# A change to a kernel

A Trainium2 kernel in raw Bass. Each change is traced through the code before it is run; then its result is given, and at the end why.

## The inputs

From the reference program:

~~~python
D_MODEL = 1024
BATCH = 1
SEQ = 512
DEPTH = 1
HEAD_DIM = 64
ATTN_HEADS = 8
ATTN_WIDTH = ATTN_HEADS * HEAD_DIM
ROPE_DIM = HEAD_DIM // 4
ROPE_THETA = 500000.0
DILATED_PATTERNS = ((128, 1), (512, 4), (2048, 16))
HG_HEADS = 4
HG_EXPAND = 128
HG_VDIM = 128
HG_KDIM = HG_HEADS * HG_EXPAND
HG_WIDTH = HG_HEADS * HG_VDIM
HG_CHUNK = 64
MIX_WIDTH = ATTN_WIDTH + HG_WIDTH
IN_SIZES = (ATTN_WIDTH, ATTN_WIDTH, ATTN_WIDTH, HG_KDIM, HG_KDIM, HG_WIDTH, HG_WIDTH)
IN_COLS = sum(IN_SIZES)
D_FF = 2816
EPS = 1e-6
NEG_INF = -1e30
DEPTH_2 = 2
N_HEADS = 8
N_KV = 2
HPG = N_HEADS // N_KV
ATTN_W = N_HEADS * HEAD_DIM
KV_W = N_KV * HEAD_DIM
CONV_CH = D_MODEL - ATTN_W
CONV_W = 3
D_MIX = ATTN_W + CONV_CH
CMP_BLOCK = 32
CMP_STRIDE = 16
CMP_HIDDEN = 256
SEL_BLOCK = 64
SEL_TOPN = 16
WINDOW = 512
WIN_QBLOCK = 128
SEL_QCHUNK = 64
N_EXPERTS = 8
TOP_K = 2
D_FF_EXPERT = 1408
N_DENSE = (DEPTH_2 + 1) // 2
N_MOE = DEPTH_2 // 2
ALPHA = (2 * DEPTH_2) ** 0.25
LN_EPS = 1e-5
def setup_inputs(seed=0):
    out = dict(first_inputs(seed))
    for name, value in second_inputs(seed + 1).items():
        if name != "x":
            out[name + "_2"] = value
    return out
def setup_inputs(seed=0):
    import zlib
    import numpy as np
    out = dict(_drawn_inputs(seed))
    spreads = {}
    factors = {'ffn1_norm': 3.188,
     'q_norm': 8.0,
     'k_norm': 8.0,
     'hg_out_norm': 4.497,
     'ffn2_norm': 5.525,
     'cmp_pos_2': 5.023,
     'cmp_b1_2': 8.0,
     'cmp_b2_2': 8.0}
    for name, (base, spread) in spreads.items():
        noise = np.random.default_rng([zlib.crc32(name.encode()), seed]).standard_normal(out[name].shape)
        drawn = base * np.exp(spread * noise) if base else spread * noise
        out[name] = jnp.asarray(drawn.astype(out[name].dtype))
    for name, factor in factors.items():
        out[name] = (out[name] * factor).astype(out[name].dtype)
    return out
~~~

## The kernel

This version passes the check below. Parts that the changes do not touch are left out, as marked.

~~~python
from contextlib import ExitStack
import numpy as np
import concourse.bass as bass
from concourse import mybir
F32 = mybir.dt.float32
F32R = mybir.dt.float32r
I32 = mybir.dt.int32
U32 = mybir.dt.uint32
ALU = mybir.AluOpType
ACT = mybir.ActivationFunctionType
AX = mybir.AxisListType
P = 128
S = 512
NT = S // P
D = 1024
KD = D // P
FF = 2816 // P
FF_PARTS = (12, 10)
HD = 64
HEADS = 8
SCALE = float(HD) ** -0.5
EPS = 1e-6
# ... lines 23 to 28 stand in the diff
ALPHA = 4.0 ** 0.25
NE = 8
FE = 1408 // P
CAP = 160
# ... lines 33 to 35 left out
EXTRA = (2 * S - NE) // CAP
PLAN = 16
NPAD = NCMP + 1
# ... lines 39 to 41 left out
DEALT = (20,) + (7,) * 8 + (8,) * 16 + (9,) * 4
WIN = 4 * NCMP
TILE = P * P // P
UPS = 12
# ... lines 46 to 52 stand in the diff
NCONST = 6 * P
def vector_columns():
    at, col = 0, {}
    names = [("ffn1_norm", 8), ("mix_norm", 8), ("ffn2_norm", 8), ("q_norm", 1), ("k_norm", 1),
# ... lines 57 to 65 left out
def stream_plan():
# ... lines 67 to 71 left out
        for part, n in enumerate(FF_PARTS):
# ... lines 73 to 82 left out
    for l in (1, 2):
        stage(f"in{l}", [ITEM] * 4)
        stage(f"tok{l}", [KD * 280])
# ... lines 86 to 91 left out
def build(nc, t, out):
    sizes, first = stream_plan()
    with ExitStack() as ctx:
        def sb(name, shape, dt=F32, on=ctx):
            return on.enter_context(nc.sbuf_tensor(name, shape, dt))
        def sem(name):
            return ctx.enter_context(nc.semaphore(name))
# ... lines 99 to 167 left out
        with ExitStack() as moe:
# ... lines 169 to 171 left out
            xtok = sb("xtok", [P, NT, D], on=moe)
            raw_m = sb("raw_m", [P, RAWS, 2 * D], on=moe)
            wmh = sb("wmh", [P, SPLITS, 2 * D], F32R, on=moe)
            wml = sb("wml", [P, SPLITS, 2 * D], F32R, on=moe)
            lastrow = sb("lastrow", [P, 2 * D], on=moe)
            xrow = sb("xrow", [P, D], on=moe)
            xrow_t = sb("xrow_t", [TAIL, D], on=moe)
# ... lines 179 to 185 left out
            y_rows = sb("y_rows", [P, D], on=moe)
            y_tail = sb("y_tail", [P, 256], on=moe)
# ... lines 188 to 200 left out
            nxt = sb("nxt", [P, 3, 2], on=moe)
            cur = sb("cur", [P, 2], on=moe)
            over = sb("over", [1, 4, (BLOCKS - 1) * NE], on=moe)
            match = sb("match", [1, 2, EXTRA, (BLOCKS - 1) * NE], on=moe)
# ... lines 205 to 210 stand in the diff
        def vec(name):
            at, n = VCOL[name]
            return vecs[:, at:at + n]
        raw_loaded = [sem("raw_loaded0"), sem("raw_loaded1")]
        hi_ready, lo_ready, item_done, evac_done = (sem(n) for n in ("hi_ready", "lo_ready", "item_done", "evac_done"))
        consts_loaded, vecs_loaded, stored = sem("consts_loaded"), sem("vecs_loaded"), sem("stored")
        x_loaded = [sem(f"x_loaded{i}") for i in range(KD)]
        raw_first, hi_first, lo_first = sem("raw_first"), sem("hi_first"), sem("lo_first")
        r_sq, r_sum, r_stat, r_rstd, r_turned, u_ready = (sem(n) for n in (
            "r_sq", "r_sum", "r_stat", "r_rstd", "r_turned", "u_ready"))
        silu_ready, gated_ready, hidden_hi, hidden_lo = (sem(n) for n in ("silu_ready", "gated_ready", "hidden_hi", "hidden_lo"))
        x_hi, x_lo = sem("x_hi"), sem("x_lo")
        act_chain, dve_chain = sem("act_chain"), sem("dve_chain")
        n_sum, n_sq, n_stat, n_rstd, n_out, n_mean, n_ctr, n_bias = (sem(n) for n in (
# ... lines 225 to 233 left out
        splits = ["ffn1", "mix", "mixed0", "ffn2", "ln_in", "mixed1", "ln1_0", "ln2_0", "mixed2", "tok"]
# ... lines 235 to 253 left out
        b_scores, b_max, b_exp, b_probs, b_turned, b_copied, b_pv = (sem(n) for n in (
            "b_scores", "b_max", "b_exp", "b_probs", "b_turned", "b_copied", "b_pv"))
        q_sq, q_stat, q_rstd, q_normed, q_turned, q_done = (sem(n) for n in (
            "q_sq", "q_stat", "q_rstd", "q_normed", "q_turned", "q_done"))
        tables1 = sem("tables1")
        g_act, g_dve = sem("g_act"), sem("g_dve")
        h_att, h_masked, h_turned, h_ktok, h_upd, h_state, h_out, h_sq, h_stat, h_rstd, h_rec = (sem(n) for n in (
# ... lines 261 to 268 left out
        x_free, qk_hi, qk_lo, p_half, p_evac, h_hi, h_lo = (sem(n) for n in (
# ... lines 270 to 273 left out
        def flat(ap):
            return ap.rearrange("p a s -> p (a s)")
# ... lines 276 to 283 left out
        def pe_block1_mixer(pe):
# ... lines 285 to 312 left out
            def updates(h):
# ... lines 314 to 316 left out
                for c in range(NCHUNK - 1):
                    rows = slice((c % 2) * CHUNK, (c % 2) * CHUNK + CHUNK)
# ... lines 319 to 342 left out
            def dense_tok(n, tt, i):
                k = (i + 4) % KD
                cols, tok = slice(k * 256, (k + 1) * 256), slice(tt * P, (tt + 1) * P)
# ... lines 346 to 385 left out
            def scores(s):
# ... lines 387 to 391 left out
                for product in range(3):
                    for g in range(2):
                        rows, at, q, k = spread(c, g, i)
# ... lines 395 to 475 left out
        def act_gates(act, step):
            if step == 0:
# ... lines 478 to 480 left out
                nc.scalar.activation(flat(hf), flat(hf), ACT.Sigmoid).then_inc(g_act, 1)
                act.preload_act_table_set(LN_EXP)
            if step == 1:
                act.wait_ge(g_dve, 3)
                nc.scalar.activation(flat(hf), flat(hf), ACT.Ln).then_inc(g_act, 1)
# ... lines 486 to 493 left out
            if step == 4:
                act.wait_ge(evac_done, first["inh"] + 6)
                nc.scalar.activation(flat(hg), flat(hg), ACT.Silu).then_inc(g_act, 1)
                act.preload_act_table_set(LN_EXP)
        def dve_gates(dve, chain, step):
            if step == 0:
# ... lines 500 to 502 left out
                nc.vector.tensor_tensor(lbv[:, 2], lb[:, 4:8], lbv[:, 0], ALU.subtract).then_inc(g_dve, 1)
# ... lines 504 to 524 left out
            if step == 2:
# ... lines 526 to 529 left out
                nc.vector.tensor_tensor(to, gc[:, :, :, CHUNK - 1:CHUNK].to_broadcast([P, 2, 2 * NCHUNK, CHUNK]), gc,
                                        ALU.subtract).then_inc(g_dve, 1)
# ... lines 532 to 535 left out
        def act_block1_mixer(act, chain):
# ... lines 537 to 549 left out
            def keys(h):
# ... lines 551 to 553 left out
                nc.scalar.copy(flat(ktok), ps[:, 3]).then_inc(h_ktok, 1)
# ... lines 555 to 568 left out
            def hold(c):
# ... lines 570 to 576 left out
                nc.scalar.copy(flat(xh[:, held(c)]), flat(pqk[:, 2 * c:2 * c + 2])).then_inc(qk_hi, 1)
# ... lines 578 to 628 left out
        def dve_block1_mixer(dve, chain):
# ... lines 630 to 667 left out
            def finish(h):
# ... lines 669 to 675 left out
                nc.vector.tensor_tensor(recurrent(wl, h), hn[:, 2], recurrent(wh, h).bitcast(F32), ALU.subtract).then_inc(h_lo, 1)
            def hold(c):
                dve.wait_ge(qk_hi, c + 1)
                nc.vector.tensor_tensor(flat(xl[:, held(c)]), flat(pqk[:, 2 * c:2 * c + 2]), flat(xh[:, held(c)]).bitcast(F32),
                                        ALU.subtract).then_inc(qk_lo, 1)
# ... lines 681 to 724 left out
            def out_lo(c):
                dve.wait_ge(x_hi, MIX0 + c + 1)
                nc.vector.tensor_tensor(xl[:, c], ps[:, 6 + c % 2], xh[:, c].bitcast(F32), ALU.subtract).then_inc(x_lo, 1)
# ... lines 728 to 744 left out
        q_hi, d_window, d_hi, d_lo = (sem(n) for n in ("q_hi", "d_window", "d_hi", "d_lo"))
        d_hidden, d_gelu, d_small, d_keys, d_chain = (sem(n) for n in ("d_hidden", "d_gelu", "d_small", "d_keys", "d_chain"))
        c_scores, c_shifted, c_exp, c_probs, c_turned, c_copied = (sem(n) for n in (
            "c_scores", "c_shifted", "c_exp", "c_probs", "c_turned", "c_copied"))
        v_half, v_u, v_gated, v_conv, gates_ready, tables2 = (sem(n) for n in (
            "v_half", "v_u", "v_gated", "v_conv", "gates_ready", "tables2"))
        o_done, o_hi, o_lo = sem("o_done"), sem("o_hi"), sem("o_lo")
# ... lines 752 to 768 left out
        def pe_mixer(pe, l, mixed_early):
# ... lines 770 to 818 left out
            for i in range(NT):
                for c in range(4):
                    for part, src in enumerate((qh, ql)):
                        for g in range(2):
                            rows, at = slice(g * HD, g * HD + HD), (i % 2) * 256 + c * 2 * NPAD
# ... lines 824 to 826 left out
            def scores(s):
# ... lines 828 to 833 left out
                for product in range(3):
                    for g in range(2):
                        rows = slice(g * HD, g * HD + HD)
# ... lines 837 to 894 left out
        def act_mixer(act, chain, l):
# ... lines 896 to 898 left out
            for j in range(4):
# ... lines 900 to 908 left out
                else:
                    act.wait_ge(item_done, n + 1)
                    dst = qh[:, 2 * j - 2:2 * j] if j < 3 else kh[:]
                    nc.scalar.copy(flat(dst), flat(ps[:, in_bank(l + 1, j):in_bank(l + 1, j) + 2])).then_inc(q_hi, 1)
# ... lines 913 to 984 left out
        def dve_mixer(dve, chain, l):
# ... lines 986 to 989 left out
            for j in range(4):
# ... lines 991 to 996 left out
                if j == 0:
# ... lines 998 to 1000 left out
                    for kv in range(2):
# ... lines 1002 to 1004 left out
                        for g in range(2):
                            src = ps[g * HD:(g + 1) * HD, in_bank(l + 1, 0) + kv].rearrange("p (m c r) -> p c m r", c=8, r=2)
                            for par in range(2):
                                rows = slice(par * HD, par * HD + HD)
# ... lines 1009 to 1017 left out
                        if kv:
                            dve.sem_inc(evac_done, 1)
                        hi, lo = windows(kv)[:, :, 0], windows(kv)[:, :, 1]
                        nc.vector.tensor_tensor(lo, wnf.rearrange("p c g n -> p c (g n)"), hi.bitcast(F32),
                                                ALU.subtract).then_inc(d_lo, 1)
                else:
                    hi, lo = (qh[:, 2 * j - 2:2 * j], ql[:, 2 * j - 2:2 * j]) if j < 3 else (kh[:], kl[:])
                    dve.wait_ge(q_hi, 3 * l + j)
                    nc.vector.tensor_tensor(flat(lo), flat(ps[:, in_bank(l + 1, j):in_bank(l + 1, j) + 2]), flat(hi).bitcast(F32),
                                            ALU.subtract).then_inc(evac_done, 1)
# ... lines 1028 to 1033 left out
            for j in range(4):
# ... lines 1035 to 1037 left out
                if j % 2 == 0:
                    dve.sem_inc(evac_done, 1)
# ... lines 1040 to 1049 left out
                dve.sem_inc(d_hidden, 1)
# ... lines 1051 to 1068 left out
            def conv_out(q):
# ... lines 1070 to 1077 left out
                dve.sem_inc(v_conv, 1)
            half_split(nb + 1, 0)
            dve.wait_ge(d_small, l + 1)
            for g in range(2):
                rows = slice(g * HD, g * HD + HD)
# ... lines 1083 to 1090 left out
            nc.vector.tensor_tensor(kcs[:, NPAD:2 * NPAD], kcf[:], kcs[:, 0:NPAD].bitcast(F32), ALU.subtract).then_inc(d_keys, 1)
# ... lines 1092 to 1094 left out
            for g in range(2):
# ... lines 1096 to 1105 left out
                nc.vector.tensor_tensor(rows16, rows16, cst[:, g, 0].unsqueeze(2).to_broadcast([P, 16, NPAD]),
                                        ALU.subtract).then_inc(c_shifted, 1)
# ... lines 1108 to 1141 left out
            def out_lo(t):
# ... lines 1143 to 1145 left out
                nc.vector.tensor_tensor(ql[:, :, cols], ps[:, 6 + t % 2].rearrange("p (c q) -> p c q", c=4),
                                        qh[:, :, cols].bitcast(F32), ALU.subtract).then_inc(o_lo, 1)
            for s in range(STEPS + 4):
# ... lines 1149 to 1170 left out
                for c in range(4):
                    if s == chunk_end(8 + c) + 3:
                        dve.wait_ge(x_hi, base + c + 1)
                        nc.vector.tensor_tensor(conv_part(wl, c), cy[:, c], conv_part(wh, c).bitcast(F32), ALU.subtract).then_inc(x_lo, 1)
        def cs_flat(g):
            return cs[:, g].rearrange("p i c n -> p (i c n)")
        m_turned, m_rows, m_logits, m_logits_out, m_folded, m_pair, m_pair_exp, m_picked, m_ranks, m_list = (sem(n) for n in (
            "m_turned", "m_rows", "m_logits", "m_logits_out", "m_folded", "m_pair", "m_pair_exp", "m_picked", "m_ranks", "m_list"))
        tables3, rows_stored = sem("tables3"), sem("rows_stored")
        e_raw = [sem(f"e_raw{i}") for i in range(RAWS)]
        e_hi, e_lo, e_done, e_pick, e_index, e_gidx, e_gather, e_xturn, e_xhi, e_xlo, e_xtail = (sem(n) for n in (
            "e_hi", "e_lo", "e_done", "e_pick", "e_index", "e_gidx", "e_gather", "e_xturn", "e_xhi", "e_xlo", "e_xtail"))
# ... lines 1183 to 1191 stand in the diff
        for name, width in MTAB:
            tab[name] = mtab[:, at:at + width]
            at += width
        iota, upper, ones, iota8, fold = (tab[n] for n in ("iota", "upper", "ones", "iota8", "fold"))
        router = tab["router"].rearrange("p (k e) -> p k e", e=32)
        rows_dram = nc.dram_tensor("token_rows", [S, D], F32, kind="Internal").ap()
        y_dram = nc.dram_tensor("expert_rows", [2 * S + CAP + 8, D], F32, kind="Internal").ap()
        y_quarters = y_dram.rearrange("r (g c) -> (r g) c", g=4)
# ... lines 1200 to 1203 left out
        def moe_size(n):
            n %= NI
            return 8 * up_size(n // 2) if n < UPS else D * min(2, FE - 2 * (n - UPS))
        def sp_moe(sp):
            def load(expert, n):
                src = t["moe"][bass.ds(expert * NI + n, 1) if not isinstance(expert, int) else slice(expert * NI + n, expert * NI + n + 1)]
                sp.dma_start(raw_m[:, n % RAWS, 0:moe_size(n)],
                             src.rearrange("o p c -> (o p) c")[:, 0:moe_size(n)]).then_inc(e_raw[n % RAWS], 16)
            sp.wait_ge(evac_done, len(sizes))
            for n in range(RAWS):
                load(0, n)
            sp.dma_start(lastrow[:], t["lastrow"].to_broadcast([P, 2 * D])).then_inc(lastrow_loaded, 16)
            for tt in range(NT):
                sp.wait_ge(m_rows, 2 * tt + 2)
                sp.dma_start(rows_dram[tt * P:(tt + 1) * P], xtok[:, tt]).then_inc(rows_stored, 16)
# ... lines 1219 to 1224 stand in the diff
                expert = sp.value_load(plan[0:1, 1, bass.ds(q + 1, 1)], min_val=0, max_val=NE - 1)
# ... lines 1226 to 1240 stand in the diff
            sp.wait_ge(stored, 16 * NT)
        def pool_moe(pool):
            def gather():
# ... lines 1244 to 1259 stand in the diff
                pool.sem_inc(e_ready, 1)
                pool.indirect_dma_start(y_dram, bass.IndirectOffsetOnAxis(ap=sidx[:, 0:1], axis=0), y_rows[:], None).then_inc(e_scatter, 16)
# ... lines 1262 to 1267 stand in the diff
                g = k % 4
                pe.wait_ge(n_bias, KD * LN["ln1_1"] + k + 1)
                mm = nc.tensor.matmul(ps[32 * g:32 * g + 32, 4], router[:, k], xT[:, k], start=(k < 4), stop=(k >= 4))
            mm.then_inc(m_logits, 1)
            def turn_rows(b):
# ... lines 1273 to 1275 left out
                for kk in range(4):
                    mm = nc.tensor.transpose(ps[:, b % 4, kk * P:(kk + 1) * P], xT[:, 4 * kh + kk, tt * P:(tt + 1) * P], ident)
# ... lines 1278 to 1301 left out
            def turn_x(p, part):
                pe.wait_ge(e_gather, p * 32 + 32)
                for k in range(4):
                    mm = nc.tensor.transpose(ps[:, part, k * P:(k + 1) * P],
                                             xrow[:, (4 * part + k) * P:(4 * part + k + 1) * P], ident)
                if part:
                    for k in range(KD):
                        mm = nc.tensor.transpose(ps[:, 2, k * TAIL:(k + 1) * TAIL], xrow_t[:, k * P:(k + 1) * P],
                                                 ident[0:TAIL, 0:TAIL])
                mm.then_inc(e_xturn, 1)
            index(0)
            turn_x(0, 0)
# ... lines 1314 to 1320 stand in the diff
                    grp, half = n // 2, n % 2
                    w, j = up_size(grp), grp // 2
                    if n == 0:
                        pe.wait_ge(e_xtail, p + 1)
                    loaded(n)
                    if half == 0 and grp >= 2:
                        pe.wait_ge(e_glu, p * 6 + (grp - 1))
                    if n == 2:
                        pe.wait_ge(e_y_act, p + 1)
                    for k in range(4):
                        both = raw_m[:, n % RAWS, 2 * w * k:2 * w * (k + 1)].rearrange("p (b c) -> p b c", b=2)
                        for g in range(ways(j)):
                            mm = nc.tensor.matmul(ps[32 * g:32 * g + 32, 2 + grp % 2, 0:P], xg_tail[:, 4 * half + k],
                                                  both[:, :, HD * g:HD * (g + 1)], start=(half == 0 and k == 0),
                                                  stop=(half == 1 and k == 3))
                    return mm
                def up_full(n):
                    grp, half = n // 2, n % 2
# ... lines 1339 to 1341 left out
                    pe.wait_ge(e_lo, p * NI + (n + 1))
                    for k in range(4):
                        kk = 4 * half + k
                        cols = slice(2 * w * k, 2 * w * (k + 1))
                        dst = ps[:, grp % 2, 0:2 * w]
                        nc.tensor.matmul(dst, xg_hi[:, kk], wmh[:, n % SPLITS, cols], start=(kk == 0), stop=False)
                        nc.tensor.matmul(dst, xg_hi[:, kk], wml[:, n % SPLITS, cols], start=False, stop=False)
                        mm = nc.tensor.matmul(dst, xg_lo[:, kk], wmh[:, n % SPLITS, cols], start=False, stop=(kk == KD - 1))
# ... lines 1350 to 1356 stand in the diff
                    rows = 32 * ways(j)
                    nc.tensor.transpose(ps[:, 5, 0:rows], hm_tail[0:rows, j], ident[0:rows, 0:rows]).then_inc(e_turn, 1)
                def chunks_of(n):
                    return range(2 * (n - UPS), min(2 * (n - UPS) + 2, FE))
                def down_tail(n):
# ... lines 1362 to 1365 left out
                    for c in chunks_of(n):
                        for g in range(4):
                            at = (c - chunks_of(n)[0]) * D + g * 256
                            mm = nc.tensor.matmul(ps[32 * g:32 * g + 32, 3, 0:256],
                                                  gg_tail[:, c // 4, TAIL * (c % 4):TAIL * (c % 4 + 1)],
                                                  raw_m[:, n % RAWS, at:at + 256], start=(c == 0), stop=(c == FE - 1))
                    return mm
                def down_full(n):
                    pe.wait_ge(e_glo, p * 3 + (chunks_of(n)[0] // 4 + 2))
                    pe.wait_ge(e_lo, p * NI + (n + 1))
                    for c in chunks_of(n):
                        for half in range(2):
                            at = (c - chunks_of(n)[0]) * D + half * S
                            cols = slice(at, at + S)
                            dst = ps[:, 6 + half]
# ... lines 1381 to 1384 left out
                for n in range(0, UPS, 4):
# ... lines 1386 to 1388 left out
                        turn_hidden(n // 4 - 1)
                    up_tail(n).then_inc(e_done, 1)
                    up_tail(n + 1).then_inc(e_done, 1)
                    up_tail(n + 2)
# ... lines 1393 to 1415 stand in the diff
                act.wait_ge(m_turned, b + 1)
                nc.scalar.copy(xtok[:, tt, kh * S:(kh + 1) * S], ps[:, b % 4]).then_inc(m_rows, 1)
            act.wait_ge(m_pair, 1)
            nc.scalar.activation(pair[:, 0], pair[:, 0], ACT.Exp).then_inc(m_pair_exp, 1)
            def split(p, n, ahead=0):
                act.wait_ge(e_raw[n % RAWS], ((p + ahead) * (NI // RAWS) + (n // RAWS + 1)) * 16)
                if not (isinstance(p, int) and n < SPLITS):
                    act.wait_ge(e_done, (p + ahead) * NI + (n - SPLITS + 1))
                cols = slice(0, moe_size(n))
                nc.scalar.copy(wmh[:, n % SPLITS, cols], raw_m[:, n % RAWS, cols]).then_inc(e_hi, 1)
# ... lines 1426 to 1431 left out
            split(0, 0)
            split(0, 1)
            act.sem_inc(e_y_act, 1)
            x_hi_part(0, 0)
# ... lines 1436 to 1442 stand in the diff
                    nc.scalar.activation(sil[:, grp % 2, 0:w], ps[:, grp % 2, 0:w], ACT.Silu)
                    nc.scalar.activation(sil_tail[0:rows, grp % 2], ps[0:rows, 2 + grp % 2, 0:HD],
                                         ACT.Silu).then_inc(e_silu, 1)
                def hidden(j):
# ... lines 1447 to 1449 left out
                    nc.scalar.copy(gg_tail[:, j, 0:32 * n], ps[:, 5, 0:32 * n]).then_inc(e_gtail, 1)
                for n in range(NI):
                    if n % 2 == 0 and 2 <= n <= UPS:
# ... lines 1453 to 1470 stand in the diff
                chain.then(nc.scalar.activation(mv[:, tt, 2:3], mv[:, tt, 1:2], ACT.Ln, bias=LN_EPS))
                nc.scalar.activation(mv[:, tt, 3:4], mv[:, tt, 2:3], ACT.Exp, scale=-0.5).then_inc(f_rstd, 1)
        def dve_moe(dve, chain):
# ... lines 1474 to 1476 left out
            nc.vector.tensor_copy(pcol[:, :, 1], tab["ids"])
# ... lines 1478 to 1488 left out
            nc.vector.tensor_tensor(pair[:, 0], top[:, :, 1], top[:, :, 0], ALU.subtract).then_inc(m_pair, 1)
# ... lines 1490 to 1492 left out
            nc.vector.tensor_tensor(is1, iota_b, at[:, :, 0:1].to_broadcast(wide), ALU.is_equal)
            chain.then(nc.vector.tensor_tensor(is2, iota_b, at[:, :, 1:2].to_broadcast(wide), ALU.is_equal))
# ... lines 1495 to 1500 left out
            nc.vector.scalar_tensor_tensor(by_token, is2, float(S), tab["ids"].unsqueeze(2).to_broadcast(wide), ALU.mult, ALU.add)
# ... lines 1502 to 1519 left out
            def indices(p):
                dve.wait_ge(e_index, p + 1)
                found = ps[:, 5, P:P + 8].rearrange("p (b c) -> p b c", b=2)
                nc.vector.tensor_copy(gidx[:], found[:, :, 1]).then_inc(e_gidx, 1)
                nc.vector.tensor_copy(nxt[:, 0], found[:, :, 0])
                nc.vector.tensor_tensor(nxt[:, 1], found[:, :, 3], tab["empty"], ALU.mult).then_inc(e_empty, 1)
                dve.wait_ge(e_empty, p + 1)
                nc.vector.tensor_tensor(nxt[:, 1], nxt[:, 1], found[:, :, 2], ALU.add).then_inc(e_next, 1)
# ... lines 1528 to 1539 left out
            wide = [1, EXTRA, more]
            turn = iota[0:1, 1:1 + EXTRA].unsqueeze(2).to_broadcast(wide)
            chain.then(nc.vector.tensor_tensor(match[:, 0], over[:, 2:3].to_broadcast(wide), turn, ALU.is_equal))
            for rowno, value in ((0, iota[0:1, NE:NE + more]), (1, over[:, 3])):
                chain.then(nc.vector.tensor_tensor(match[:, 1], match[:, 0], value.unsqueeze(1).to_broadcast(wide), ALU.mult))
                chain.then(nc.vector.tensor_reduce(plan_f[:, rowno, NE:NE + EXTRA], match[:, 1], AX.X, ALU.add))
            chain.then(nc.vector.tensor_scalar(plan_f[:, 0, NP_AT:NP_AT + 1], over[:, 1, more - 1:more], float(NE), None, ALU.add))
            chain.then(nc.vector.tensor_scalar(plan_f[:, 1, NP_AT:NP_AT + 1], plan_f[:, 0, NP_AT:NP_AT + 1], -1.0, None, ALU.add))
            nc.vector.tensor_copy(plan[:], plan_f[:]).then_inc(m_list, 1)
            def split(p, n, ahead=0):
                dve.wait_ge(e_hi, (p + ahead) * NI + (n + 1))
                cols = slice(0, moe_size(n))
                nc.vector.tensor_tensor(wml[:, n % SPLITS, cols], raw_m[:, n % RAWS, cols], wmh[:, n % SPLITS, cols].bitcast(F32),
                                        ALU.subtract).then_inc(e_lo, 1)
            def x_lo_part(p, part):
                dve.wait_ge(e_xhi, p * 2 + (part + 1))
                cols = slice(4 * part, 4 * part + 4)
                nc.vector.tensor_tensor(xg_lo[:, cols].rearrange("p k c -> p (k c)"), ps[:, part],
                                        xg_hi[:, cols].rearrange("p k c -> p (k c)").bitcast(F32), ALU.subtract).then_inc(e_xlo, 1)
            split(0, 0)
            split(0, 1)
            dve.sem_inc(e_stored, 1)
            dve.sem_inc(e_glo, 1)
            x_lo_part(0, 0)
# ... lines 1564 to 1570 stand in the diff
                    dve.wait_ge(e_silu, p * 6 + (grp + 1))
                    nc.vector.tensor_tensor(hm[:, 4 * j:4 * j + ng, HD * b:HD * (b + 1)],
                                            sil[:, b, 0:w].rearrange("p (g c) -> p g c", g=ng),
                                            ps[:, b, w:2 * w].rearrange("p (g c) -> p g c", g=ng), ALU.mult)
                    nc.vector.tensor_tensor(hm_tail[0:32 * ng, j, HD * b:HD * (b + 1)], sil_tail[0:32 * ng, b],
                                            ps[0:32 * ng, 2 + b, HD:P], ALU.mult).then_inc(e_glu, 1)
                def hidden(j):
                    dve.wait_ge(e_ghi, p * 3 + (j + 1))
                    n = ways(j)
# ... lines 1580 to 1585 stand in the diff
                    nc.vector.tensor_copy(cur[:], nxt[:, 0])
# ... lines 1587 to 1630 stand in the diff
                    finish(tt - 1)
            finish(NT - 1)
        @block.sync
        def _(sp):
            for part in range(2):
                sp.dma_start(by_part(raw[:, 0, 0:ITEM], part), by_part(t["ffn1_up"][0], part)).then_inc(
                    raw_loaded[0] if part else raw_first, 16)
            def load_items(n0, count, size, source):
                def step(n, slot, half, j):
                    if not (isinstance(n, int) and n < 2):
                        sp.wait_ge(lo_ready, n - 1)
                    at = source[j] if isinstance(j, int) else source[bass.ds(j, 1)].rearrange("o p c -> (o p) c")
                    if not (isinstance(n, int) and n == 0):
                        sp.dma_start(raw[:, slot, 0:size], at).then_inc(raw_loaded[slot], 16)
                item_loop(sp, n0, count, step)
# ... lines 1646 to 1659 left out
            for l in range(2):
                load_items(first[f"in{l + 1}"], 4, ITEM, t[f"in{l + 1}"][0:4])
                load_items(first[f"tok{l + 1}"], 1, KD * 280, t[f"tok{l + 1}"])
# ... lines 1663 to 1668 left out
        def act_split(n, slot, half, size):
            nc.scalar.wait_ge(raw_loaded[slot], (half + 1) * 16)
# ... lines 1671 to 1673 left out
        def dve_split(n, slot, half, size):
            nc.vector.wait_ge(hi_ready, n + 1)
            nc.vector.tensor_tensor(wl[:, slot, 0:size], raw[:, slot, 0:size], wh[:, slot, 0:size].bitcast(F32),
                                    ALU.subtract).then_inc(lo_ready, 1)
# ... lines 1678 to 1686 left out
            def then(self, ins):
                self.n += 1
                ins.then_inc(self.s, 1)
                self.eng.wait_ge(self.s, self.n)
# ... lines 1691 to 1748 left out
        def _(act):
# ... lines 1750 to 1767 left out
            def norm_stats(name, n):
# ... lines 1769 to 1777 left out
                nc.scalar.activation(mean_square, ps[:, 3], ACT.Square, scale=float(KD) ** 0.5).then_inc(n_sq, 1)
# ... lines 1779 to 1883 left out
        def _(dve):
            chain = Chain(dve, dve_chain)
            def rms_lo(name, c, i=None):
                dve.wait_ge(x_hi, split_base[name] + (c if i is None else i) + 1)
                nc.vector.scalar_tensor_tensor(xl[:, c], xT[:, c], vec(RMS_GAIN[name])[:, c:c + 1], xh[:, c].bitcast(F32),
                                               ALU.mult, ALU.subtract).then_inc(x_lo, 1)
# ... lines 1890 to 1896 left out
            def norm(name, n):
# ... lines 1898 to 1901 left out
                for k in range(KD):
                    nc.vector.tensor_tensor(xT[:, k], xT[:, k], ps[:, 3], ALU.subtract).then_inc(n_ctr, 1)
                dve.wait_ge(n_ctr, 2 * KD * (i + 1))
                dve.wait_ge(n_rstd, i + 1)
                def low(k):
                    dve.wait_ge(x_hi, split_base[name] + k + 1)
                    nc.vector.scalar_tensor_tensor(xl[:, k], xT[:, k], vec(b)[:, k:k + 1], xh[:, k].bitcast(F32), ALU.add,
                                                   ALU.subtract).then_inc(x_lo, 1)
# ... lines 1910 to 1917 left out
            def ffn(name, ups, old, new, after=None, norm_name=None):
                for part, count in enumerate(FF_PARTS):
                    n0 = first[f"{name}_up{part}"]
                    u0 = ups + (FF_PARTS[0] if part else 0)
                    def up(n, slot, half, j):
# ... lines 1923 to 1946 left out
                        nc.vector.tensor_tensor(lo, gated[:, slot], hi.bitcast(F32),
                                                ALU.subtract).then_inc(hidden_lo, 1)
# ... lines 1949 to 1991 left out
            for part in range(2):
                for c in range(4 * part, 4 * part + 4):
                    rms_lo("ffn1", c)
                    if c % 4 == 0:
                        dve.wait_ge(hi_ready if part else hi_first, 1)
                        nc.vector.tensor_tensor(by_part(wl[:, 0, 0:ITEM], part), by_part(raw[:, 0, 0:ITEM], part),
                                                by_part(wh[:, 0, 0:ITEM].bitcast(F32), part), ALU.subtract).then_inc(
# ... lines 1999 to 2039 left out
        def _(pe):
# ... lines 2041 to 2071 left out
            def columns(stage, count, chunks, hi_x, lo_x, ready, base, order=None, rms=None, norm=None):
                order = order or range(chunks)
                def step(n, slot, half, j):
# ... lines 2075 to 2085 left out
                    last = isinstance(j, int) and j == count - 1
# ... lines 2087 to 2149 left out
            def tokens(n, width):
                slot = n % 2
                wait_item(n)
                for tt in range(NT):
# ... lines 2154 to 2157 left out
                    tok = slice(tt * P, (tt + 1) * P)
# ... lines 2159 to 2201 left out
def expert_layout(wg, wu, wd):
# ... lines 2203 to 2211 left out
    rows = wd[:, np.array(order).reshape(-1)].reshape(NE, FE, P, D)
# ... lines 2213 to 2215 left out
def shape_constants():
# ... lines 2217 to 2223 left out
    half = HD // 8
# ... lines 2225 to 2245 left out
    tok = np.arange(NT)[None, :, None] * P + p[:, :, None]
# ... lines 2247 to 2250 left out
def lay_out(i):
# ... lines 2252 to 2284 left out
    for l in range(2):
# ... lines 2286 to 2292 left out
        pairs = np.arange(HEADS * HD).reshape(2, 4, HD).transpose(1, 0, 2).reshape(-1)
        u, bg, cg = (w[:, 1304 + 512 * n:1816 + 512 * n] for n in range(3))
        ucg = np.concatenate([u.reshape(D, 4, 1, P), cg.reshape(D, 4, 1, P)], axis=2).reshape(D, D)
        t[f"in{l + 1}"] = column_layout(np.concatenate([kc, vc, w[:, pairs], ks, kw, ucg, bg], axis=1))
        t[f"tok{l + 1}"] = token_layout(np.concatenate([vs, vw, w[:, 1280:1304]], axis=1), 280)
        t[f"cmp{l + 1}"] = np.ascontiguousarray(
            i["cmp_w1_2"][l].reshape(4, 8, P, 256).transpose(0, 2, 1, 3)).reshape(4, P, ITEM)
        w_o = i["w_o_2"][l]
        t[f"out{l + 1}"] = column_layout(np.concatenate([w_o[pairs], w_o[512:]], axis=0))
        small = np.zeros((P, 480), np.float32)
        w2 = i["cmp_w2_2"][l].reshape(2, 2, P, HD).transpose(0, 2, 1, 3)
        small[:, 0:256] = np.concatenate([w2[0], w2[0]], axis=2).reshape(P, 256)
        small[:, 256:384] = w2[1].reshape(P, P)
        small[:, 384:448] = i["cmp_b2_2"][l, 1][None, :]
        small[:, 448:480] = i["cmp_pos_2"][l].reshape(2, 16, P).transpose(2, 0, 1).reshape(P, 32)
# ... lines 2308 to 2311 left out
    q, tok = np.arange(P), np.arange(P)[:, None] + P * np.arange(NT)[None, :]
    empty = np.stack([2 * S + q, 2 * S + P + q % 32], axis=1)
    stretch = np.stack([q * 0 + 1, q * 0 + 4], axis=1)
    router = np.zeros((P, KD, 32), np.float32)
    router[:, :, 0:NE] = i["moe_router_2"][0].reshape(KD, P, NE).transpose(1, 0, 2)
# ... lines 2317 to 2323 stand in the diff
    return t
def kernel(**inputs):
    import concourse.bacc as bacc
    from concourse.bass_utils import run_bass_kernel_spmd
# ... lines 2328 to 2330 left out
    shape = (S, D)
# ... lines 2332 to 2334 left out
    return got.reshape(1, S, D)
~~~

## The check

Each version is built for the chip and then run in the instruction-level simulator with its race detector on. The run must end, and the outputs must be finite and agree with the reference within bounds. A version can fail by a data race, a semaphore race, a deadlock, NaN or inf, wrong values, a read of memory that it has not written, or a refusal by the build. The simulator fills memory that was never written with NaN and refuses most reads of bytes that still belong to an earlier tile.

## Change 1, to the kernel above

~~~diff
--- before.py
+++ after.py
@@ -23,6 +23,7 @@
 LN_EPS = 1e-5
 NEG = -1e30
 LN_EXP = "natural_log_exp_and_others"
+SILU = "silu_and_others"
 CHUNK = 64
 NCHUNK = S // CHUNK
 NCMP = S // 16 - 1
@@ -46,7 +47,8 @@
 NI = UPS + 6
 RAWS, SPLITS = 6, 3
 MTAB = (("iota", WIDE), ("upper", P), ("ones", P), ("iota8", NE), ("fold", NE), ("ids", NT), ("empty", 2), ("stretch", 2),
-        ("shift", 2), ("router", KD * 32))
+        ("shift", 2), ("router", KD * 32),
+        ("tokens", S))
 SLOT = 24 * TILE
 ITEM = 16 * TILE
 IDENT, ONES_D, ONES_H, ROT, HMASK, LESS_D = (P * i for i in range(6))
@@ -205,6 +207,9 @@
             plan_f = sb("plan_f", [1, 2, PLAN], on=moe)
             plan = sb("plan", [1, 2, PLAN], I32, on=moe)
             bn = sb("bn", [P, NT, 2, 6], on=moe)
+            yin = sb("yin", [P, 2, 2, D], on=moe)
+            onehot = sb("onehot", [P, 2, S], on=moe)
+            at_row = sb("at_row", [P, 3, 2], on=moe)
             mv = sb("mv", [P, NT, 4], on=moe)
         ps = ctx.enter_context(nc.psum_tensor("ps", [P, 8, S], F32))
         ident = consts[:, IDENT:IDENT + P]
@@ -1183,9 +1188,11 @@
         e_silu, e_glu, e_turn, e_ghi, e_gtail, e_glo, e_next, e_sidx, e_y_act, e_y_dve, e_scatter, e_stored = (sem(n) for n in (
             "e_silu", "e_glu", "e_turn", "e_ghi", "e_gtail", "e_glo", "e_next", "e_sidx", "e_y_act", "e_y_dve", "e_scatter", "e_stored"))
         e_cols, e_empty, e_wide, e_ready = sem("e_cols"), sem("e_empty"), sem("e_wide"), sem("e_ready")
-        lastrow_loaded = sem("lastrow_loaded")
-        y_loaded = [sem(f"y_loaded{i}") for i in range(NT)]
-        f_stat, f_rstd, f_row = sem("f_stat"), sem("f_rstd"), sem("f_row")
+        lastrow_loaded, e_row = sem("lastrow_loaded"), sem("e_row")
+        y_loaded = sem("y_loaded")
+        AT_BANK = (0, 4, 2, 6)
+        f_sum, f_stat, f_rstd, f_row = sem("f_sum"), sem("f_stat"), sem("f_rstd"), sem("f_row")
+        y_cleared, y_added, f_part = sem("y_cleared"), sem("y_added"), sem("f_part")
         NP_AT = PLAN - 1
         at = 0
         tab = {}
@@ -1219,6 +1226,11 @@
             for n in range(RAWS, NI):
                 sp.wait_ge(e_done, n - RAWS + 1)
                 load(0, n)
+                if n == RAWS:
+                    sp.wait_ge(y_added, 1)
+                if n < RAWS + 2 * NT:
+                    for part in (n - RAWS,):
+                        sp.dma_start(y_dram[part * P:(part + 1) * P], yin[:, 0, 0]).then_inc(y_cleared, 16)
             sp.wait_ge(m_list, 1)
             passes = sp.value_load(plan[0:1, 0, NP_AT:NP_AT + 1], min_val=NE, max_val=NE + EXTRA)
             with sp.Fori(0, passes - 1) as q:
@@ -1226,15 +1238,6 @@
                 for n in range(NI):
                     sp.wait_ge(e_done, q * NI + (NI + n - RAWS + 1))
                     load(expert, n)
-            last = sp.value_load(plan[0:1, 1, NP_AT:NP_AT + 1], min_val=NE - 1, max_val=NE + EXTRA - 1)
-            for n in range(2):
-                sp.wait_ge(e_done, last * NI + (NI + n - RAWS + 1))
-                sp.sem_inc(e_raw[n], 16)
-            sp.wait_ge(e_scatter, passes * 32)
-            for tt in range(NT):
-                for c in range(2):
-                    sp.dma_start(raw_m[:, 2 + tt, c * D:(c + 1) * D],
-                                 y_dram[c * S + tt * P:c * S + (tt + 1) * P]).then_inc(y_loaded[tt], 16)
             for tt in range(NT):
                 sp.wait_ge(f_row, tt + 1)
                 sp.dma_start(out[tt * P:(tt + 1) * P], xtok[:, tt]).then_inc(stored, 16)
@@ -1244,16 +1247,23 @@
                 pool.indirect_dma_start(xrow[:], None, rows_dram, bass.IndirectOffsetOnAxis(ap=gidx[:, 0:1], axis=0)).then_inc(e_gather, 16)
                 pool.indirect_dma_start(xrow_t[:], None, rows_dram,
                                         bass.IndirectOffsetOnAxis(ap=gidx[0:TAIL, 1:2], axis=0)).then_inc(e_gather, 16)
-            pool.wait_ge(e_gidx, 1)
-            pool.wait_ge(rows_stored, 16 * NT)
-            gather()
-            pool.wait_ge(m_list, 1)
-            passes = pool.value_load(plan[0:1, 0, NP_AT:NP_AT + 1], min_val=NE, max_val=NE + EXTRA)
-            with pool.Fori(0, passes) as p:
+            def gather_next(p):
                 pool.wait_ge(e_gidx, p + 2)
                 pool.wait_ge(e_xturn, p * 2 + 2)
                 pool.sem_inc(e_ready, 1)
                 gather()
+            pool.wait_ge(e_gidx, 1)
+            pool.wait_ge(rows_stored, 16 * NT)
+            gather()
+            nc.gpsimd.memset(yin[:, 0, 0], 0.0).then_inc(y_added, 1)
+            for tt in range(NT):
+                ins = nc.gpsimd.tensor_scalar(xtok[:, tt], xtok[:, tt], ALPHA, None, ALU.mult)
+            ins.then_inc(y_added, 1)
+            pool.wait_ge(m_list, 1)
+            passes = pool.value_load(plan[0:1, 0, NP_AT:NP_AT + 1], min_val=NE, max_val=NE + EXTRA)
+            with pool.Fori(0, passes - 1) as p:
+                gather_next(p)
+                pool.wait_ge(y_cleared, 16 * 2 * NT)
                 pool.wait_ge(e_y_act, p + 2)
                 pool.wait_ge(e_y_dve, p + 1)
                 pool.wait_ge(e_sidx, p + 1)
@@ -1262,6 +1272,17 @@
                 pool.indirect_dma_start(y_quarters, bass.IndirectOffsetOnAxis(ap=sidx[:, 1:2], axis=0), y_tail[:], None).then_inc(e_scatter, 16)
                 pool.wait_ge(e_scatter, p * 32 + 32)
                 pool.sem_inc(e_stored, 1)
+            for part in range(2):
+                if part:
+                    pool.wait_ge(y_added, 6)
+                for tt in (2 * part, 2 * part + 1):
+                    for c in range(2):
+                        pool.dma_start(yin[:, tt % 2, c], y_dram[c * S + tt * P:c * S + (tt + 1) * P]).then_inc(y_loaded, 16)
+                pool.wait_ge(y_loaded, 64 * (part + 1))
+                for tt in (2 * part, 2 * part + 1):
+                    for c in range(2):
+                        nc.gpsimd.tensor_tensor(xtok[:, tt], xtok[:, tt], yin[:, tt % 2, c], ALU.add).then_inc(y_added, 1)
+                        pool.wait_ge(y_added, 3 + 2 * tt + c)
         def pe_moe(pe):
             pe.wait_ge(tables3, 16)
             for k in range(KD):
@@ -1314,7 +1335,11 @@
             turn_x(0, 1)
             pe.wait_ge(m_list, 1)
             passes = pe.value_load(plan[0:1, 0, NP_AT:NP_AT + 1], min_val=NE, max_val=NE + EXTRA)
-            with pe.Fori(0, passes) as p:
+            def residual(tt):
+                pe.wait_ge(y_added, 4 + 2 * tt)
+                for half in range(2):
+                    nc.tensor.matmul(ps[:, AT_BANK[tt] + half], ident, xtok[:, tt, half * S:(half + 1) * S], start=True, stop=False)
+            def one_pass(p, final):
                 def loaded(n):
                     pe.wait_ge(e_raw[n % RAWS], p * (16 * NI // RAWS) + (16 * (n // RAWS) + 16))
                 def up_tail(n):
@@ -1350,7 +1375,7 @@
                     return mm
                 def turn_hidden(j):
                     pe.wait_ge(e_glu, p * 6 + (2 * j + 2))
-                    if j == 1:
+                    if j == 1 and not final:
                         pe.wait_ge(e_next, p + 2)
                     for g in range(ways(j)):
                         nc.tensor.transpose(ps[:, 4, g * P:(g + 1) * P], hm[:, 4 * j + g], ident)
@@ -1393,23 +1418,49 @@
                     up_tail(n + 3)
                     up_full(n + 2).then_inc(e_done, 1)
                     up_full(n + 3).then_inc(e_done, 1)
-                    if n == 4:
+                    if n == 4 and not final:
                         index(p + 1)
                 down_full(UPS)
                 down_full(UPS + 1)
                 turn_hidden(2)
-                turn_x(p + 1, 0)
+                if not final:
+                    turn_x(p + 1, 0)
                 down_tail(UPS).then_inc(e_done, 1)
                 down_tail(UPS + 1).then_inc(e_done, 1)
                 down_tail(UPS + 2)
                 down_tail(UPS + 3)
                 down_full(UPS + 2).then_inc(e_done, 1)
                 down_full(UPS + 3).then_inc(e_done, 1)
-                turn_x(p + 1, 1)
+                if not final:
+                    turn_x(p + 1, 1)
                 down_full(UPS + 4)
+                if final:
+                    residual(0)
+                    residual(1)
                 down_tail(UPS + 4).then_inc(e_done, 1)
                 down_tail(UPS + 5)
                 down_full(UPS + 5).then_inc(e_done, 1)
+            with pe.Fori(0, passes - 1) as p:
+                one_pass(p, False)
+            one_pass(pe.value_load(plan[0:1, 1, NP_AT:NP_AT + 1], min_val=NE - 1, max_val=NE + EXTRA - 1), True)
+            passes = pe.value_load(plan[0:1, 0, NP_AT:NP_AT + 1], min_val=NE, max_val=NE + EXTRA)
+            pe.wait_ge(e_y_dve, passes)
+            pe.wait_ge(e_y_act, passes + 1)
+            for tt in range(NT):
+                tok = slice(tt * P, (tt + 1) * P)
+                if tt >= 2:
+                    residual(tt)
+                for half in range(2):
+                    nc.tensor.matmul(ps[:, AT_BANK[tt] + half], onehot[:, 0, tok], y_rows[:, half * S:(half + 1) * S], start=False, stop=False)
+                for g in (0, 2, 1, 3):
+                    if g == 1:
+                        pe.wait_ge(f_part, 2 * tt + 2)
+                    rows = slice(32 * g, 32 * g + 32)
+                    mm = nc.tensor.matmul(ps[:, AT_BANK[tt] + g // 2, (g % 2) * 256:(g % 2) * 256 + 256], onehot[rows, 1, tok], y_tail[rows],
+                                          start=False, stop=(g % 2 == 1))
+                    if g % 2 == 0:
+                        mm.then_inc(f_part, 1)
+                mm.then_inc(f_sum, 1)
         def act_moe(act, chain):
             for b in range(8):
                 tt, kh = b // 2, b % 2
@@ -1436,7 +1487,7 @@
             x_hi_part(0, 1)
             act.wait_ge(m_list, 1)
             passes = act.value_load(plan[0:1, 0, NP_AT:NP_AT + 1], min_val=NE, max_val=NE + EXTRA)
-            with act.Fori(0, passes) as p:
+            def one_pass(p, final):
                 def silu(grp):
                     w, rows = up_size(grp), 32 * ways(grp // 2)
                     act.wait_ge(e_done, p * NI + (2 * grp + 2))
@@ -1453,18 +1504,22 @@
                         silu(n // 2 - 1)
                     if n in (6, 10, 14):
                         hidden((n - 6) // 4)
-                    if n == 14:
+                    if n == 14 and not final:
                         x_hi_part(p + 1, 0)
-                    if n == 16:
+                    if n == 16 and not final:
                         x_hi_part(p + 1, 1)
                     if n + 2 < NI:
                         split(p, n + 2)
-                    else:
+                    elif not final:
                         split(p, n + 2 - NI, 1)
                 act.wait_ge(e_done, p * NI + NI)
                 act.wait_ge(e_sidx, p + 1)
                 nc.scalar.activation(y_rows[:, 0:S], ps[:, 6], ACT.Copy, scale=cur[:, 0:1])
                 nc.scalar.activation(y_tail[:], ps[:, 3, 0:256], ACT.Copy, scale=cur[:, 1:2]).then_inc(e_y_act, 1)
+            act.preload_act_table_set(SILU)
+            with act.Fori(0, passes - 1) as p:
+                one_pass(p, False)
+            one_pass(act.value_load(plan[0:1, 1, NP_AT:NP_AT + 1], min_val=NE - 1, max_val=NE + EXTRA - 1), True)
             act.preload_act_table_set(LN_EXP)
             for tt in range(NT):
                 act.wait_ge(f_stat, tt + 1)
@@ -1564,7 +1619,7 @@
             x_lo_part(0, 1)
             dve.wait_ge(m_list, 1)
             passes = dve.value_load(plan[0:1, 0, NP_AT:NP_AT + 1], min_val=NE, max_val=NE + EXTRA)
-            with dve.Fori(0, passes) as p:
+            def one_pass(p, final):
                 def glu(grp):
                     w, j, b = up_size(grp), grp // 2, grp % 2
                     ng = ways(j)
@@ -1580,6 +1635,9 @@
                     cols = slice(4 * j, 4 * j + n)
                     nc.vector.tensor_tensor(gg_lo[:, cols].rearrange("p k c -> p (k c)"), ps[:, 4, 0:n * P],
                                             gg_hi[:, cols].rearrange("p k c -> p (k c)").bitcast(F32), ALU.subtract).then_inc(e_glo, 1)
+                def chain_row(ins, i):
+                    ins.then_inc(e_row, 1)
+                    dve.wait_ge(e_row, p * 3 + (i + 1))
                 def current():
                     dve.wait_ge(e_stored, p + 1)
                     dve.wait_ge(e_next, p + 1)
@@ -1587,44 +1645,52 @@
                     nc.vector.tensor_tensor(nxt[:, 2], nxt[:, 1], tab["stretch"], ALU.mult).then_inc(e_wide, 1)
                     dve.wait_ge(e_wide, p + 1)
                     nc.vector.tensor_tensor(sidx[:], nxt[:, 2], tab["shift"], ALU.add).then_inc(e_sidx, 1)
+                def place():
+                    chain_row(nc.vector.tensor_tensor(at_row[:, 0], nxt[:, 1], tab["empty"], ALU.subtract), 0)
+                    chain_row(nc.vector.tensor_scalar(at_row[:, 1], at_row[:, 0], float(S), -float(S), ALU.is_ge, ALU.mult), 1)
+                    chain_row(nc.vector.tensor_tensor(at_row[:, 2], at_row[:, 0], at_row[:, 1], ALU.add), 2)
+                    for part in range(2):
+                        nc.vector.tensor_scalar(onehot[:, part], tab["tokens"], at_row[:, 2, part:part + 1], None, ALU.is_equal)
                 for n in range(NI):
                     if n % 2 == 0 and 2 <= n <= UPS:
                         glu(n // 2 - 1)
                     if n in (6, 10, 14):
                         hidden((n - 6) // 4)
-                    if n == 14:
+                    if n == 14 and not final:
                         x_lo_part(p + 1, 0)
-                    if n == 16:
+                    if n == 16 and not final:
                         x_lo_part(p + 1, 1)
                     if n + 2 < NI:
                         split(p, n + 2)
-                    else:
+                    elif not final:
                         split(p, n + 2 - NI, 1)
-                    if n == 1:
-                        current()
-                    if n == 3:
+                    if n == 3 and not final:
                         row = dve.value_load(plan[0:1, 0, bass.ds(p + 1, 1)], min_val=0, max_val=BLOCKS * NE - 1)
                         expert = dve.value_load(plan[0:1, 1, bass.ds(p + 1, 1)], min_val=0, max_val=NE - 1)
                         choose(p + 1, bass.ds(row, 1), bass.ds(expert, 1))
-                    if n == 8:
+                    if n == 5:
+                        current()
+                        place()
+                    if n == 8 and not final:
                         dve.wait_ge(e_gather, p * 32 + 32)
                         dve.wait_ge(e_sidx, p + 1)
                         indices(p + 1)
                 dve.wait_ge(e_done, p * NI + NI)
                 nc.vector.tensor_scalar(y_rows[:, S:D], ps[:, 7], cur[:, 0:1], None, ALU.mult).then_inc(e_y_dve, 1)
+            with dve.Fori(0, passes - 1) as p:
+                one_pass(p, False)
+            one_pass(dve.value_load(plan[0:1, 1, NP_AT:NP_AT + 1], min_val=NE - 1, max_val=NE + EXTRA - 1), True)
             def finish(tt):
                 dve.wait_ge(f_rstd, tt + 1)
-                chain.then(nc.vector.scalar_tensor_tensor(xtok[:, tt], xtok[:, tt], mv[:, tt, 0:1], lastrow[:, 0:D],
+                chain.then(nc.vector.scalar_tensor_tensor(xtok[:, tt], flat(ps[:, AT_BANK[tt]:AT_BANK[tt] + 2]), mv[:, tt, 0:1], lastrow[:, 0:D],
                                                           ALU.subtract, ALU.mult))
                 nc.vector.scalar_tensor_tensor(xtok[:, tt], xtok[:, tt], mv[:, tt, 3:4], lastrow[:, D:2 * D],
                                                ALU.mult, ALU.add).then_inc(f_row, 1)
             dve.wait_ge(lastrow_loaded, 16)
             for tt in range(NT):
-                dve.wait_ge(y_loaded[tt], 32)
-                chain.then(nc.vector.scalar_tensor_tensor(xtok[:, tt], xtok[:, tt], ALPHA, raw_m[:, 2 + tt, 0:D], ALU.mult, ALU.add))
-                chain.then(nc.vector.tensor_tensor(xtok[:, tt], xtok[:, tt], raw_m[:, 2 + tt, D:2 * D], ALU.add))
+                dve.wait_ge(f_sum, tt + 1)
                 for half in range(2):
-                    ins = nc.vector.bn_stats(bn[:, tt, half], xtok[:, tt, half * S:(half + 1) * S])
+                    ins = nc.vector.bn_stats(bn[:, tt, half], ps[:, AT_BANK[tt] + half])
                 chain.then(ins)
                 nc.vector.bn_aggr(mv[:, tt, 0:2], bn[:, tt].rearrange("p h s -> p (h s)")).then_inc(f_stat, 1)
                 if tt >= 1:
@@ -2317,7 +2383,8 @@
     parts = {"iota": np.broadcast_to(np.concatenate([q, P + q % 32]), (P, WIDE)), "upper": q[:, None] < q[None, :],
              "ones": np.ones((P, P)), "iota8": np.broadcast_to(np.arange(NE), (P, NE)),
              "fold": q[:, None] % 32 == np.arange(NE)[None, :], "ids": tok, "empty": -empty, "stretch": stretch,
-             "shift": empty * stretch + np.stack([q * 0, q // 32], axis=1), "router": router.reshape(P, KD * 32)}
+             "shift": empty * stretch + np.stack([q * 0, q // 32], axis=1), "router": router.reshape(P, KD * 32),
+             "tokens": np.broadcast_to(np.arange(S), (P, S))}
     t["mtab"] = np.concatenate([np.asarray(parts[n], np.float32) for n, _ in MTAB], axis=1)
     t["lastrow"] = np.stack([i["ln2_g_2"][1], i["ln2_b_2"][1]]).reshape(1, 2 * D)
     t["moe"] = expert_layout(i["moe_wg_2"][0], i["moe_wu_2"][0], i["moe_wd_2"][0])
~~~

### Trace

1. Hunks in order:
- `SILU` names a table set.
- `MTAB` gains `("tokens", S)`, 2 KiB a partition.
- SBUF gains `yin` (16 KiB), `onehot` (4 KiB) and `at_row` (24 bytes).
- Semaphores: `e_row`, one `y_loaded`, `f_sum`, `y_cleared`, `y_added`, `f_part`; `AT_BANK` is (0,4,2,6).
- SP clears 1024 rows of `y_dram` and loses the fake `e_raw` increments and `raw_m` reloads.
- Pool clears `yin`, scales `xtok`, loops `passes - 1` times, then loads and adds `y_dram`.
- PE, ACT and DVE peel the last pass with `final`; PE adds `residual` and one-hot matmuls.
- DVE moves `current()` from n=1 to n=5, adds `place()`, and normalises out of PSUM.
- The host adds the `tokens` table.

2. Clearing. `range(RAWS, NI)` is 6..17; `n < RAWS + 2 * NT` is n < 14, so parts 0..7 cover rows 0..1023. The total is 8*16 = 128, equal to `16 * 2 * NT`. SP waits for `y_added` 1, posted by the memset. The memset stands before Pool's `m_list` wait and needs only `e_gidx` 1 and `rows_stored`, so it does not hang behind SP. Pool waits for 128 before its first scatter, which orders the clears before the scatters and before the later loads into `yin`.

3. Scaling `xtok`. ACT writes it and SP stores it to `rows_dram`; Pool waits for `rows_stored` 64 first, so the gathers still see unscaled rows. `y_added` goes to 1 at the memset, 2 at the fourth scale, then 3 + 2*tt + c at the adds. `residual(tt)` waits for 4 + 2*tt: 4, 6, 8, 10, each the second add of its tile. Part 1 waits for 6 before reusing `yin`. `y_loaded` is awaited at 64 and 128, four DMAs each.

4. Does the first add read a scaled tile that is unordered? No wait for `y_added` 2 precedes it, only program order on Pool. The Trainium skill, on the GPSIMD engine, says that the hazard between consecutive Pool instructions concerns partitions written by a different core; core k serves the same 16 partitions in both instructions and finishes its share before starting the next. Scale and add have identical partitions and layout, and a whole pass loop lies between. On the chip this holds. How strictly the detector sees it is not printed, so a residue remains.

5. Pass counts. PE, ACT, DVE and Pool loop over 0..passes-2, and the first three run the last with p = passes-1. Gathers: one plus passes-1 equals passes. `index`, `choose`, `turn_x` and split-ahead are all skipped in the final pass. SP loads pass q+1 for q up to passes-2. With 8 passes the final split 2 waits for a real load, so the removed fake increments are not missed. `e_stored` reaches 1 + passes-1 = passes, which is what final `current()` wants (p + 1). No wait is left unpaid.

6. `current()` at n=5. It waits for `e_stored` p+1, from Pool's work for pass p-1, whose needs (`y_cleared`, `e_y_act`, `e_y_dve`, `e_sidx`, `e_gidx`, `e_xturn`) are all met by pass p-1. `indices(p+1)` at n=8 waits for `e_sidx` p+1, and `chain_row` finishes reading `nxt[:, 1]` earlier. `cur` is not overwritten before the preceding pass has evacuated. PE's `e_next` p+2 at its n=8 is still fed by DVE n=8. No cycle.

7. `place()`. The table `empty` holds -empty, and `nxt[:, 1]` is dest - empty for a filled slot, else 0. Subtracting the table gives dest or empty (at least 1024). Row 700 becomes 700 - 512 = 188; row 100 stays; 1024 becomes 512, matching no token. Shapes are [P,2], the scalar is [P,1], and `e_row` is awaited at 3p+1, 3p+2, 3p+3. Tail partition 32g+s carries slot s and quarter g, as the scatter does. The final pass's rows in `y_dram` stay zero, so nothing counts twice.

8. Early `residual(0)` and `residual(1)` write banks 0, 1, 4, 5 before `down_tail(UPS + 4)`. Banks 0 and 1: `turn_hidden(2)` waits for `e_glu` 6p+6, after the last silu and glu. Bank 4: `down_full(UPS + 4)` has chunks 8, 9 and waits for `e_glo` 3p+4, the third hidden. Bank 5 is the question: does ACT's `gg_tail` copy of j=2 still read it? `down_full(16)` also waits for `e_lo` p*NI+17. That needs ACT's split 16, placed after `hidden(2)` at n=14. ACT is strict FIFO by the Trainium skill, so the copy is complete. Closed.

9. Late banks. `residual(2)` uses banks 2, 3 and `residual(3)` banks 6, 7, after `e_y_dve` passes and `e_y_act` passes+1 (initial 1 plus one per pass). Those cover the reads of 3, 6 and 7; bank 2 was freed by `e_glu`. `y_rows`, `y_tail` and earlier DVE `onehot` are complete by the same waits.

10. Row tiles. The PSUM page of the Trainium skill forbids different row tiles writing one bank at once. Order is g=0 to bank+0, g=2 to bank+1, wait `f_part` 2tt+2, then g=1 to bank+0 and g=3 to bank+1. Trip tt=0 waits 2, tt=3 waits 8, with two increments each. The overlapping pairs lie in different banks. The preceding K=128 matmul occupies every row group and is not a separate row tile. `start=True` spans all 512 columns and all quadrants, so later products add. K=32 at partitions 0/32/64/96 is an allowed position.

11. Finish. DVE waits for `f_sum` tt+1 on g=3, and matmuls complete in order. `bn_stats` reads 512 fp32 in one bank; `flat(ps[...])` is the one PSUM tensor input and is contiguous. Overwriting `xtok[:, tt]` follows PE's read. PE's next tile uses other banks.

12. Space. About 22 KiB is added, while `raw_m` and other allocations remain; many allocations are omitted, so the total cannot be formed. `mtab`'s declaration is also omitted.

13. Weighing. The riskiest new access is bank 5 under `residual(1)`, closed by `e_lo` p*NI+17. Possible remaining faults are the unwaited Pool scale-to-add pair and unseen space. The forecast is a pass.

Verdict before the run: it passes the check (chance of passing: 73 in 100).

### Result

The version failed with a data race.

~~~text
RaceCondition: Single-core race (core 0)
READ(xtok) without proper synchronization with prior op WRITE(xtok) which is Pool instruction #107, but this READ is only synchronized with Pool instructions through #106.
Prior Instruction I-1277 :  PL TensorScalarPtr out=[dt.float32@xtok_set:[[4096, 128], [1, 1024]]] in=[dt.float32@xtok_set:[[4096, 128], [1, 1024]], 1.4142135623730951] op0=AluOpType.mult reverse0=False op1=AluOpType.bypass reverse1=False apply_transpose=False is_tensor_scalar_addr=False is_scalar_tensor_tensor=False is_tensor_tensor_scan=False negate_second_output=False 
Current Instruction I-1339 :  PL TensorTensor wait:S[y_loaded]>=64 out=[dt.float32@xtok_set:[[4096, 128], [1, 1024]]] in=[dt.float32@xtok_set:[[4096, 128], [1, 1024]], dt.float32@yin_set:[[4096, 128], [1, 1024]]] op=AluOpType.add  update:S[y_added]++1
~~~

## Trying a fix

Steps 4 and 13 left this pair open. I-1339 is the first `ALU.add` on `xtok`, waiting only for `y_loaded` 64; I-1277, Pool #107, is an `ALU.mult` scale, beyond the synchronised #106. The add needs `y_added` 2, posted by the fourth scale.

~~~diff
--- before.py
+++ after.py
@@ -1274,6 +1274,5 @@
                 pool.sem_inc(e_stored, 1)
             for part in range(2):
-                if part:
-                    pool.wait_ge(y_added, 6)
+                pool.wait_ge(y_added, 6 if part else 2)
                 for tt in (2 * part, 2 * part + 1):
                     for c in range(2):
~~~

The value 2 needs the memset and the fourth scale, so the wait covers all four scales before any add. Both increments precede it on Pool, so it cannot hang, and the increments of the adds come after it. It adds no space and leaves every later count unchanged. Later adds already wait for 3 + 2*tt + c. The remaining risk is a second fault in the final sums or the PSUM banks, which the run did not reach. Chance of passing: 80 in 100.

The patched version passed the check.

The run confirms that with `pool.wait_ge(y_added, 6 if part else 2)` the version meets the check's bounds and no second fault shows; the patched version was not run on a chip. The patch cures the fault and keeps the whole change. It gives up only the freedom of part 0's loads into `yin` to be issued before the last scale completes; the wait could also stand after the `y_loaded` wait.

## Why change 1 failed

The deciding rule comes from the message: a Pool read needs a completion wait or an explicit drain that covers an earlier Pool write of the same bytes, and program order does not count. Before the change DVE scaled and added in `chain.then(...)`, which waits after each instruction; the move to Pool kept such waits after the adds only.

The chip would probably be unharmed (not run): both operands start at partition 0 and span 128 partitions, so each core reads its own 16, while the Trainium skill's GPSIMD page describes stale reads of partitions that a different core wrote.

The trace in hindsight. Step 4 found the exact place, then discounted it with the same-core map and the pass loop lying between. That argument bears on the chip. How the check treats Pool program order the step left as "a residue", and the forecast of a pass took that order as enough.

The printed code pointed the other way: each add is followed by `pool.wait_ge(y_added, 3 + 2 * tt + c)` on the same queue, over the same partitions, and part 1 waits for 6. Those waits would be pointless between the two adds of one tile if order on Pool sufficed. Step 3 listed these counts, and step 4 saw that no wait for `y_added` 2 precedes the first add, but neither set that beside the waits after the adds.

Step 13 named the Pool pair as a residual, yet ranked bank 5 as the riskiest access. The recounted figures of the other steps stand: a `y_cleared` total of 128 from eight clearing DMAs, 10 posts of `y_added` in all, and `e_lo` p*NI+17.

To carry over. When work moves to Pool as a chain of dependent instructions, check for every read of a Pool-written buffer that a completion wait or an explicit drain covers the writer, including the first trip of a loop whose later trips are covered by its own counter.
